# A change to a kernel

A Trainium2 kernel in raw Bass. Each change is traced through the code before it is run; then its result is given, and at the end why.

## The inputs

From the reference program:

~~~python
D_MODEL = 1024
BATCH = 1
SEQ = 256
DEPTH = 2
GRID_W = 64
CTX_LEN = 256
EPS = 1e-6
F_FLOOR = 1e-20
N_MOD = 6
HG_WIDTH = 512
HG_HEADS = 4
HG_DIM = HG_WIDTH // HG_HEADS
CHUNK = 16
SC_WIDTH = 512
SC_HALF = SC_WIDTH // 2
CONV_W = 3
IN_COLS = 5 * HG_WIDTH + 3 * SC_WIDTH
SPLITS = tuple(HG_WIDTH * i for i in range(1, 6)) + (5 * HG_WIDTH + SC_WIDTH, 5 * HG_WIDTH + 2 * SC_WIDTH)
PEER_HEADS = 8
PEER_QDIM = 256
PEER_HALF = PEER_QDIM // 2
N_KEYS = 128
N_EXPERTS = N_KEYS * N_KEYS
PEER_TOPK = 16
PEER_BLOCK = 128
DEPTH_2 = 4
N_MIXERS = 3
N_META = 16
NORM_EPS = 1e-6
FOX_HEADS = 16
FOX_HEAD_DIM = D_MODEL // FOX_HEADS
FOX_Q_BLOCK = 128
FOX_IN = 4 * D_MODEL + FOX_HEADS
GLA_HEADS = 4
GLA_DK = D_MODEL // 2 // GLA_HEADS
GLA_DV = D_MODEL // GLA_HEADS
GLA_GATE_RANK = 16
GLA_GATE_NORMALIZER = 16.0
GLA_CHUNK = 64
GLA_QK = GLA_HEADS * GLA_DK
GLA_V = GLA_HEADS * GLA_DV
GLA_IN = 2 * GLA_QK + 2 * GLA_V + GLA_GATE_RANK
GDN_HEADS = 8
GDN_DK = 128
GDN_DV = 128
def setup_inputs(seed=0):
    out = dict(first_inputs(seed))
    for name, value in second_inputs(seed + 1).items():
        if name != "x":
            out[name + "_2"] = value
    return out
def setup_inputs(seed=0):
    import zlib
    import numpy as np
    out = dict(_drawn_inputs(seed))
    spreads = {}
    factors = {'ctx': 2.673,
     'c_ctx': 3.692,
     'fox_q_gain_2': 8.0,
     'fox_k_gain_2': 8.0,
     'gla_o_gain_2': 4.93,
     'gdn_o_gain_2': 7.38}
    for name, (base, spread) in spreads.items():
        noise = np.random.default_rng([zlib.crc32(name.encode()), seed]).standard_normal(out[name].shape)
        drawn = base * np.exp(spread * noise) if base else spread * noise
        out[name] = __import__('jax').numpy.asarray(drawn.astype(out[name].dtype))
    for name, factor in factors.items():
        out[name] = (out[name] * factor).astype(out[name].dtype)
    return out
~~~

## The kernel

This version passes the check below. Parts that the changes do not touch are left out, as marked.

~~~python
import numpy as np
from collections import namedtuple
from contextlib import ExitStack, contextmanager
import concourse.bass as bass
from concourse import mybir
from concourse.alu_op_type import AluOpType as ALU
F32 = mybir.dt.float32
F32R = mybir.dt.float32r
I32 = mybir.dt.int32
U32 = mybir.dt.uint32
ACT = mybir.ActivationFunctionType
AX = mybir.AxisListType.X
P = 128
D = 1024
KD = D // P
EPS = 1e-6
SEQ = 256
TWO = 2 * SEQ
DEPTH = 2
HG_HEADS = 4
GRID_W = 64
# ... lines 22 to 25 left out
LEVELS = 7
# ... lines 27 to 39 left out
def small_columns():
    at = 0
# ... lines 42 to 51 left out
def const_columns():
    at = 0
# ... lines 54 to 59 left out
def constants():
# ... lines 61 to 71 left out
    put("decay_incl", np.where(i[:, None] > i[None, :], NEG, 0.0))
    put("decay_strict", np.where(i[:, None] < i[None, :], 1.0, 0.0))
    both = np.zeros((P, LEVELS + 1, P), np.int32)
    fwd = np.zeros((P, LEVELS, P), np.float32)
    for l in range(LEVELS):
        m = 1 << l
        same = (i[:, None] // (2 * m)) == (i[None, :] // (2 * m))
        left = (i // m) % 2 == 0
        fwd[:, l] = same & left[:, None] & ~left[None, :]
        both[:, l] = same & (left[:, None] != left[None, :])
    both[:, LEVELS] = np.eye(P)
    both[:, LEVELS - 1] += both[:, LEVELS]
    put("fwd", fwd.reshape(P, -1))
# ... lines 85 to 90 stand in the diff
@contextmanager
def stage(k, name, signals):
    k.stages += 1
    sems = [k.nc.alloc_semaphore(f"{name}_{s}_{k.stages}") for s in signals.split()]
    settle(k, 2)
    k.signals.append(sems)
    with k.nc.Block() as block:
        yield block, namedtuple("Signals", signals)(*sems)
def settle(k, kept):
# ... lines 100 to 104 left out
def sbuf(k, es, name, shape, dtype=F32):
    k.stages += 1
    return es.enter_context(k.nc.sbuf_tensor(f"{name}_{k.stages}", shape, dtype))
class Order:
    def __init__(self, eng, sem):
        self.eng, self.sem, self.n = eng, sem, 0
    def __call__(self, ins):
        self.n += 1
        ins.then_inc(self.sem, 1)
        self.eng.wait_ge(self.sem, self.n)
def fill(k, pe, n, bank):
    for _ in range(n):
# ... lines 117 to 145 left out
def load_unit(k, sp, u):
    if u < len(k.units):
        src, n = k.units[u]
        sp.dma_start(k.ring[:, u % RING, 0:n], src).then_inc(k.landed[u % RING], 16)
class Norm:
# ... lines 151 to 158 left out
        self.bank = k.bank[BANKS - 1][:, 0:T]
    def done(self, s):
# ... lines 161 to 164 left out
    def act_root(self, act, s):
        act.wait_ge(s.sum, 1)
        act.activation(self.rstd[:, :], self.bank, ACT.Ln, scale=1.0 / D, bias=self.k.eps[:, 0:1]).then_inc(s.logged, 1)
        act.wait_ge(s.logged, 1)
        act.activation(self.rstd[:, :], self.rstd[:, :], ACT.Exp, scale=-0.5).then_inc(s.root, 1)
    def act_shift(self, act, s, c):
        if self.shift is not None:
            act.wait_ge(s.scaled, c + 1)
            for (t0, n, g), (_, _, b) in zip(self.gain(c), self.shift(c)):
                part = self.out[:, c, t0:t0 + n]
# ... lines 175 to 186 left out
    def dve_scale(self, dve, s, c):
# ... lines 188 to 195 left out
        last.then_inc(s.scaled, 1)
# ... lines 197 to 201 left out
        def _(sp):
            sp_side(sp, s)
        @block.scalar
        def _(act):
            norm.act_squares(act, s)
            norm.act_root(act, s)
        @block.tensor
        def _(pe):
            norm.pe_sum(pe, s)
        @block.vector
        def _(dve):
            norm.dve_add(dve, s)
            for c in range(KD):
                norm.dve_scale(dve, s, c)
# ... lines 216 to 222 left out
        for _ in range(2):
# ... lines 224 to 234 left out
def stream(k, name, outs, x, evict, signals="", gain=None, norm=None, split_x=None, ahead=True, tables=False,
           pe_side=nothing, act_side=nothing, dve_side=nothing, tail=3, pool_side=None, sp_side=None, sp_end=None):
    first, n_units = k.used, sum(o[0] for o in outs)
    k.used += n_units
    k.done += n_units
    made_from, k.made = k.made, min(len(k.units), k.used + (SPLIT - 1 if ahead else 0))
# ... lines 241 to 258 left out
    before = lambda u: evicted[u - 1] if u > 0 else 0
    def width(u):
        return k.units[u][1]
    with ExitStack() as es, stage(k, name, "x_high x_low took squares added sum logged root scaled shifted " + signals) as (block, s):
# ... lines 263 to 273 left out
        def _(sp):
            if sp_side is not None:
                sp_side(sp, s)
            for u in range(made_from, made_to):
                sp.wait_ge(k.low_made, count(u))
                load_unit(k, sp, u + RING)
            if sp_end is not None:
                sp_end(sp, s)
        if pool_side is not None:
            @block.gpsimd
            def _(pool):
                pool_side(pool, s)
        @block.tensor
        def _(pe):
# ... lines 288 to 294 left out
            for u, (c, j) in enumerate(unit_of):
# ... lines 296 to 300 left out
                for i in range(min(KD, KT - j * KD)):
# ... lines 302 to 304 left out
                    cols = slice(i * m, (i + 1) * m)
# ... lines 306 to 323 left out
        def _(act):
            made = made_from
# ... lines 326 to 364 left out
        def _(dve):
            made = made_from
# ... lines 367 to 409 left out
def copy(k, eng, out, in_):
    if eng is k.nc.scalar:
        return eng.copy(out, in_)
    return eng.tensor_copy(out, in_)
def transpose_chunks(k, name, jobs):
    groups = [jobs[i:i + 4] for i in range(0, len(jobs), 4)]
    with stage(k, name, "turned act_took dve_took") as (block, s):
        @block.tensor
        def _(pe):
            for g, group in enumerate(groups):
                if g >= BANKS:
                    pe.wait_ge((s.act_took, s.dve_took)[g % 2], (g - BANKS) // 2 + 1)
                for i, (out, in_) in enumerate(group):
                    m, n = in_.shape
                    last = pe.transpose(k.bank[g % BANKS][0:n, i * P:i * P + m], in_, k.ident[0:m, 0:m])
                last.then_inc(s.turned, 1)
        def take(eng, mine, took):
            for g, group in enumerate(groups):
                if g % 2 == mine:
                    eng.wait_ge(s.turned, g + 1)
                    for i, (out, in_) in enumerate(group):
                        m, n = in_.shape
                        last = copy(k, eng, out, k.bank[g % BANKS][0:n, i * P:i * P + m])
                    last.then_inc(took, 1)
        @block.scalar
        def _(act):
            take(act, 0, s.act_took)
        @block.vector
        def _(dve):
            take(dve, 1, s.dve_took)
def modulation(k):
    with ExitStack() as es:
# ... lines 442 to 445 left out
            def _(act):
                act.activation(cond[:, :, 0], k.small("c_ctx"), ACT.Silu)
                act.activation(cond[:, :, 1], k.small("c"), ACT.Silu).then_inc(s.done, 1)
                act.wait_ge(s.done, 1)
                act.copy(parts[:, :, 0, :], cond[:, :, :]).then_inc(s.high, 1)
            @block.vector
            def _(dve):
                dve.wait_ge(s.high, 1)
                dve.tensor_tensor(parts[:, :, 1, :], cond[:, :, :], parts[:, :, 0, :].bitcast(F32), ALU.subtract)
        n_units, first = DEPTH * 48, k.used
        n_groups = n_units // 4
        k.used += n_units
        with stage(k, "modulate", "w_high w_low took turned added multiplied") as (block, s):
            rows = sbuf(k, es, "rows", [4, 2, 4 * P])
# ... lines 460 to 462 left out
            def _(sp):
                for u in range(n_units):
                    sp.wait_ge(s.w_low, u + 1)
                    load_unit(k, sp, u + RING)
            @block.tensor
            def _(pe):
                def turn(g):
                    pe.wait_ge(s.took, g + 1)
                    if g >= 2:
                        pe.wait_ge(s.added, g - 1)
                    for i in range(4):
                        last = pe.matmul(k.bank[4 + g % 2][:, 2 * i:2 * i + 2], rows[:, g % 2, i * P:(i + 1) * P], fold,
                                         start=True, stop=True)
                    last.then_inc(s.turned, 1)
# ... lines 477 to 502 left out
            def _(dve):
                def take(g):
                    dve.wait_ge(s.turned, g + 1)
                    l, c = divmod(4 * g, 48)
                    bias = k.small("b_mod")[:, 4 * g:4 * g + 4].unsqueeze(2).broadcast_to([P, 4, 2])
                    dve.tensor_tensor(k.mods[:, l, c:c + 4, :], k.bank[4 + g % 2][:, 0:8].rearrange("p (c q) -> p c q", q=2),
                                      bias, ALU.add).then_inc(s.added, 1)
# ... lines 510 to 518 left out
    with ExitStack() as es, stage(k, "bounds", "order exps subs") as (block, s):
# ... lines 520 to 524 left out
        def _(dve):
# ... lines 526 to 532 left out
            for l in range(DEPTH):
                dve.tensor_tensor(e[:, l, :], lb[:, l, :], top[:, :], ALU.subtract).then_inc(s.subs, 1)
            dve.wait_ge(s.exps, 1)
# ... lines 536 to 544 left out
        def _(act):
            load_tables(act)
            act.wait_ge(s.subs, 2)
            act.activation(e[:, :, :], e[:, :, :], ACT.Exp).then_inc(s.exps, 1)
def both_ways(gain):
    return lambda c: [(0, SEQ, gain(c)[:, 0:1]), (SEQ, SEQ, gain(c)[:, 1:2])]
def halves(ap, m, side):
    return ap.rearrange("p h (n two m) -> p h n two m", two=2, m=m)[:, :, :, side, :]
class HgrnSide:
    signals = "turned side_took sig gated fed logs order summed"
    def __init__(self, k, l, values, z, sums, low, gate):
        self.k, self.l, self.values, self.z, self.sums, self.low, self.gate = k, l, values, z, sums, low, gate
    def pe(self, pe, s):
        k = self.k
        for c in range(HG_HEADS):
# ... lines 560 to 565 left out
            last.then_inc(s.turned, 1)
    def act(self, act, s):
        k, l, z, sums, low = self.k, self.l, self.z, self.sums, self.low
        def gates(n):
# ... lines 570 to 572 left out
            act.activation(z[:, n, :], z[:, n, :], ACT.Sigmoid, scale=-1.0).then_inc(s.sig, 1)
            act.wait_ge(s.sig, n + 1)
            act.activation(sums[:, n, :], sums[:, n, :], ACT.Identity, scale=upper, bias=lower).then_inc(s.gated, 1)
# ... lines 576 to 580 left out
        def turned(c):
            act.wait_ge(s.turned, c + 1)
            act.copy(k.v[:, :, c * P:(c + 1) * P], k.bank[SIDE_BANKS[c % 2]][:, :].rearrange("p (i d) -> p i d", i=4)).then_inc(s.side_took, 1)
# ... lines 584 to 608 left out
    def dve(self, dve, s):
        k, sums, low = self.k, self.sums, self.low
        order = Order(dve, s.order)
        one = k.ones[:, 0:1].broadcast_to([P, SEQ])
        first, second = slice(0, SEQ), slice(SEQ, TWO)
# ... lines 614 to 623 left out
        def end(n):
            last = scan(n, second)
            if n >= HG_HEADS:
                order(last)
                order(dve.tensor_copy(k.back_total[:, n - HG_HEADS:n - HG_HEADS + 1], sums[:, n, TWO - 1:TWO]))
                order(dve.tensor_tensor(sums[:, n, :], low[:, n, :], sums[:, n, :], ALU.subtract))
# ... lines 630 to 632 left out
        for n in range(4):
            yield n + 9
            begin(n)
            end(n)
            yield n + 11
            feed(n + 4)
        for n in range(4, 8):
            yield 2 * n + 7
            begin(n)
# ... lines 642 to 711 stand in the diff
                if m == 0:
# ... lines 713 to 774 stand in the diff
        grow = sbuf(k, es, "grow", [P, 2, HG_HEADS, SEQ])
        sq = sbuf(k, es, "sq", [P, HG_HEADS * SEQ])
        rstd = sbuf(k, es, "rstd", [P, HG_HEADS * SEQ])
        @block.gpsimd
        def _(pool):
            conv.run(pool, s, from_state)
        @block.vector
        def _(dve):
            order = Order(dve, s.order)
            if from_state:
                for h in range(HG_HEADS):
                    last = dve.tensor_scalar(grow[:, 1, h, :], bc[:, 1, h, :], k.back_total[:, h:h + 1], None, ALU.add)
# ... lines 787 to 798 left out
        def _(act):
            if from_state:
                act.activation(grow[:, 0, :, :], bc[:, 0, :, :], ACT.Exp).then_inc(s.grown, 1)
                act.wait_ge(s.shifted, 1)
                act.activation(grow[:, 1, :, :], grow[:, 1, :, :], ACT.Exp).then_inc(s.grown, 1)
# ... lines 804 to 812 left out
            act.activation(rstd[:, :], rstd[:, :], ACT.Exp, scale=-0.5).then_inc(s.root, 1)
# ... lines 814 to 831 left out
def hgrn_states(k, s0, key, bc):
    with ExitStack() as es, stage(k, "states", "grown fed turned took summed") as (block, s):
        dec = sbuf(k, es, "dec", [P, 2, HG_HEADS, SEQ])
        turned = sbuf(k, es, "turned", [P, 2, 2, HG_HEADS, P])
        @block.scalar
        def _(act):
            for h in range(HG_HEADS):
                act.activation(dec[:, 0, h, :], bc[:, 0, h, :], ACT.Exp, scale=-1.0, bias=bc[:, 0, h, SEQ - 1:SEQ])
            act.activation(dec[:, 1, :, :], bc[:, 1, :, :], ACT.Exp, scale=-1.0).then_inc(s.grown, 1)
        @block.vector
        def _(dve):
            dve.wait_ge(s.grown, 1)
            dve.tensor_tensor(dec[:, :, :, :], dec[:, :, :, :], key[:, :, :, :], ALU.mult).then_inc(s.fed, 1)
            for n in range(4):
                dve.wait_ge(s.turned, n + 1)
                dve.tensor_copy(turned[:, n // 2, n % 2, :, :],
                                k.bank[n][:, :].rearrange("p (h d) -> p h d", h=HG_HEADS)).then_inc(s.took, 1)
            dve.wait_ge(s.summed, 1)
            for d in range(2):
                dve.tensor_copy(k.state[:, d, :, :], k.bank[4 + d][:, :].rearrange("p (h d) -> p h d", h=HG_HEADS))
        @block.tensor
        def _(pe):
            fill(k, pe, 12, 0)
            pe.wait_ge(s.fed, 1)
            for n in range(4):
# ... lines 857 to 859 left out
                last.then_inc(s.turned, 1)
# ... lines 861 to 867 left out
class ShortConv:
# ... lines 869 to 874 left out
    def run(self, pool, s, from_state):
# ... lines 876 to 881 left out
        for tap in (0, 2):
            order(pool.tensor_tensor(product[:, :, :], u[:, :, :], weights(tap), ALU.mult))
            for c in (slice(0, 2), slice(2, 4)):
                step = GRID_W if self.grid and c.start == 2 else 1
                rows = SEQ // GRID_W if self.grid and c.start == 0 else 1
# ... lines 887 to 889 left out
                near, far = slice(0, width - step), slice(step, width)
# ... lines 891 to 905 left out
def token_mixer_1(k, l, norm):
    with ExitStack() as es:
        proj = sbuf(k, es, "proj", [P, 28, TWO])
        H = k.H
        last_layer = l == DEPTH - 1
        outs = [(1, P, 0, TWO)] * 12 + [(1, P, SEQ, SEQ) if last_layer else (1, P, 0, TWO)] * 20
        with ExitStack() as inner:
            values = sbuf(k, inner, "values", [P, HG_HEADS, TWO])
            open_weights(k, inner)
            def evict(dve, c, bank, s):
                t0, n = outs[c][2:]
                at = c if c < 8 else c - 4
                return dve.tensor_copy(values[:, c - 8, :] if c in range(8, 12) else proj[:, at, t0:t0 + n], bank[:, 0:n])
            gate = lambda c: proj[:, 12 + c, outs[16 + c][2]:TWO]
            side = HgrnSide(k, l, values, proj[:, 0:8, :], H, proj[:, 20:28, :], gate)
            stream(k, "w_in", outs, H[:, :, :], evict, norm=norm, ahead=False, tables=True, signals=side.signals,
                   pe_side=side.pe, act_side=side.act, dve_side=side.dve)
        for n, s0 in enumerate((0, SEQ)):
            part = lambda c: proj[:, c:c + 4, s0:s0 + SEQ]
            both = lambda ap: ap[:, 0:8, s0:s0 + SEQ].rearrange("p (d h) t -> p d h t", d=2)
            bc, key = both(H), both(proj)
            with ExitStack() as inner:
                att = sbuf(k, inner, "att", [P, 2, HG_HEADS, SEQ])
# ... lines 929 to 935 left out
SLOTS = 8
class Choice:
    def __init__(self, k, es):
        self.k = k
        self.keys = sbuf(k, es, "subkeys", [P, 2 * PEER_HEADS, N_KEYS])
# ... lines 941 to 943 left out
        self.where = sbuf(k, es, "where", [P, 2, TOPK], U32)
# ... lines 945 to 949 left out
        self.part = sbuf(k, es, "part", [P, 2, TOPK], U32)
        self.part_f = sbuf(k, es, "part_f", [P, 2, TOPK])
        self.hot = sbuf(k, es, "hot", [P, 2, TOPK, TOPK])
        self.index = sbuf(k, es, "index", [P, 2, TOPK])
        self.steps = 0
    def choose(self, dve, s, g):
        full = [P, TOPK, TOPK]
        i, h = divmod(g, PEER_HEADS)
        best, where, where_f, cand, top, pos = self.best, self.where, self.where_f, self.cand, self.top, self.pos
        part, part_f, hot, index = self.part, self.part_f, self.hot, self.index
        pair = lambda ap: [ap[:, c, :] for c in range(2)]
# ... lines 961 to 1026 left out
def peer(k, a, l, tiles, norm):
    H = k.H
# ... lines 1029 to 1068 left out
        rows = sbuf(k, es, "rows", [P, SLOTS - 2, 2 * D])
# ... lines 1070 to 1078 left out
        keys, scores, expert, top, lowest = choice.keys, choice.scores, choice.expert, choice.top, choice.lowest
# ... lines 1080 to 1107 left out
            def turn(i):
                pe.wait_ge(s.out_rows, i + 1)
                if i + 1 < NT:
                    pe.wait_ge(s.took, 4 * (i + 2))
                for c in range(KD):
                    last = pe.transpose(k.bank[6 + c // 4][:, (c % 4) * P:(c % 4 + 1) * P], out_rows[:, c * P:(c + 1) * P], k.ident)
                last.then_inc(s.turned, 1)
# ... lines 1115 to 1144 left out
            def exps(g):
                if g > 0:
                    act.wait_ge(s.spread, g)
                act.activation(top[:, g % 4, :], top[:, g % 4, :], ACT.Exp, bias=lowest[:, g % 4:g % 4 + 1],
                               accum_out=total[:, g % 4:g % 4 + 1]).then_inc(s.grown, 1)
# ... lines 1150 to 1261 left out
    bank = lambda c: k.bank[SIDE_BANKS[(job + c) % 2]]
# ... lines 1263 to 1297 left out
        def _(pe):
            for n in range(len(chunks)):
                pe.wait_ge(s.squares, n + 1)
                if n >= BANKS:
                    pe.wait_ge(s.logged, n - BANKS + 1)
                pe.matmul(k.bank[n % BANKS][:, 0:T2], ones, sq[:, n, :], start=True, stop=True).then_inc(s.summed, 1)
            pe.wait_ge(s.logged, len(chunks) - BANKS + 1)
            fill(k, pe, 20, 0)
        @block.vector
        def _(dve):
            for n in range(0, len(chunks), 2):
                dve.wait_ge(s.root, n // 2 + 1)
                x, c = chunks[n]
                dve.scalar_tensor_tensor(out=x[:, c:c + 2, :], in0=x[:, c:c + 2, :], scalar=sets[n // KD][1], in1=rstd[:, n:n + 2, :],
                                         op0=ALU.mult, op1=ALU.mult).then_inc(s.normed, 1)
            if gated is not None:
                out, gate = gated
                dve.wait_ge(s.normed, len(chunks) // 2)
                dve.tensor_tensor(out, sets[0][0], gate, ALU.mult)
def fox(k, a, j, gain):
    H = k.H
# ... lines 1319 to 1398 left out
def fox_attention(k, q, kk, v, gate, f):
    H = k.H
    steps = []
    for g in range(4):
        steps += [("last", g), ("pair", 2 * g), ("pair", 2 * g + 1)]
    NS = len(steps)
    rows_of = [1 if kind == "last" else 2 for kind, _ in steps]
# ... lines 1406 to 1419 left out
        def score_bank(n, r):
            return k.bank[2 * (n % 2) + r]
# ... lines 1422 to 1432 left out
        def _(pool):
            for ap in (end_high, end_low):
                pool.tensor_copy(ap[:, :, :], k.causal[:, 0:P].unsqueeze(1).broadcast_to([P, KD, P])).then_inc(s.cleared, 1)
            pool.tensor_copy(c_rows[:, :], k.causal[:, 0:1].broadcast_to([P, T2])).then_inc(s.cleared, 1)
            pool.tensor_copy(pick_last[:, :], k.causal[:, 0:1].broadcast_to([P, 4 * P])).then_inc(s.cleared, 1)
# ... lines 1438 to 1596 left out
def gla(k, a, gain):
    H = k.H
# ... lines 1599 to 1606 left out
        att = sbuf(k, es, "att", [P, 3, NH, T2])
# ... lines 1608 to 1719 left out
    steps = [("diag", 0)] + [("level", l) for l in range(LEVELS)] + [("cross", 0), ("cross", 1)]
    with ExitStack() as es, stage(k, "gla_attend", "apart decayed scaled scored took order") as (block, s):
        dif = sbuf(k, es, "dif", [P, 2, NH, T2])
        kh = sbuf(k, es, "kh", [P, 2, NH, T2])
        qh = sbuf(k, es, "qh", [P, 2, NH, T2])
# ... lines 1725 to 1742 left out
        def _(pool):
            for j in range(1, len(steps)):
                view, middle, near, far = spans(*steps[j])
                if j >= 3:
                    pool.wait_ge(s.scaled, j - 1)
                out = dif[:, j % 2, :, :]
                pool.tensor_tensor(view(out, 0), middle(b[:, :, :]).broadcast_to(near), view(b[:, :, :], 0), ALU.subtract)
                pool.tensor_tensor(view(out, 1), view(b[:, :, :], 1), middle(b[:, :, :]).broadcast_to(far), ALU.subtract).then_inc(s.apart, 1)
        @block.scalar
        def _(act):
            for j in range(1, len(steps)):
                view, *_ = spans(*steps[j])
                act.wait_ge(s.apart, j)
                d = dif[:, j % 2, :, :]
                for side in range(2):
                    last = act.activation(view(d, side), view(d, side), ACT.Exp)
                last.then_inc(s.decayed, 1)
# ... lines 1760 to 1816 left out
def gdn(k, a, gain):
    H = k.H
    NH = GDN_HEADS
    with ExitStack() as es:
        qkv = sbuf(k, es, "qkv", [P, 24, T2])
        gate = sbuf(k, es, "gate", [P, NH, T2])
        rows = sbuf(k, es, "rows", [NH, 7, T2])
# ... lines 1824 to 1912 left out
        with ExitStack() as es2:
            A, U, X, XT = (sbuf(k, es2, n, [P, NH, T2]) for n in ("A", "U", "X", "XT"))
# ... lines 1915 to 1927 left out
def gdn_prepare(k, qkv, rows, A, U, X, XT, qg, last_decay, column, kT, vT, grow):
# ... lines 1929 to 1934 left out
    with ExitStack() as es, stage(k, "gdn_prepare", "ready expd lned order sums high low cleared columns coled rowed eyes filled act_took dve_took") as (block, s):
        tmp = sbuf(k, es, "tmp", [NH, 2, T2])
        ea = sbuf(k, es, "ea", [NH, 1])
        sums = sbuf(k, es, "sums", [64, 2, T2], F32R)
        pick, minus = (sbuf(k, es, n, [64, NH], F32R) for n in ("pick", "minus"))
        eye = sbuf(k, es, "eye", [P, P], F32R)
        later = sbuf(k, es, "later", [P, P], F32R)
        fade, both = X, XT
        took = (s.dve_took, s.act_took)
        @block.gpsimd
        def _(pool):
            pool.tensor_copy(sums[:, :, :], k.causal[0:64, 0:1].unsqueeze(1).broadcast_to([64, 2, T2])).then_inc(s.cleared, 1)
            for i, (t0, n) in enumerate(TILES2):
                cols = slice(t0, t0 + n)
                pool.wait_ge(s.act_took, 6 * i + 6)
                pool.tensor_tensor(qg[:, :, cols], q[:, :, cols], grow[:, :, cols], ALU.mult)
# ... lines 1951 to 2021 left out
        def _(pe):
# ... lines 2023 to 2025 left out
            for j, (what, i, g) in enumerate(jobs):
# ... lines 2027 to 2036 left out
                for h in range(4):
                    hh = 4 * g + h
                    at = slice(h * P, h * P + n)
# ... lines 2040 to 2056 left out
def gdn_inverse(k, U, X, XT, Z):
    NH = GDN_HEADS
    levels = lambda i: LEVELS if TILES2[i][1] == P else 4
    steps = [(l, i, g) for l in range(LEVELS) for i in range(3) for g in range(2) if l < levels(i)]
    at = {step: j for j, step in enumerate(steps)}
    part = lambda ap, i, g: ap[0:TILES2[i][1], 4 * g:4 * g + 4, TILES2[i][0]:TILES2[i][0] + TILES2[i][1]]
    one = lambda ap, i, h: ap[0:TILES2[i][1], h, TILES2[i][0]:TILES2[i][0] + TILES2[i][1]]
    final = lambda l, i: l == levels(i) - 1
    FIRST = sum(l == 0 for l, _, _ in steps)
    with ExitStack() as es, stage(k, "gdn_inverse", "masked lower copied joined took turned back") as (block, s):
# ... lines 2067 to 2075 left out
        def _(pool):
            for j, (l, i, g) in enumerate(steps):
                n = TILES2[i][1]
                if l == 1:
                    pool.wait_ge(s.took, at[0, i, g] + 1)
                elif l > 1:
                    pool.wait_ge(s.lower, at[l - 1, i, g] + 1 - FIRST)
                mask = k.fwd[0:n, l, 0:n].unsqueeze(1).broadcast_to([n, 4, n])
                pool.tensor_tensor(part(UM, i, g), part(U, i, g), mask, ALU.mult).then_inc(s.masked, 1)
        @block.tensor
        def _(pe):
# ... lines 2087 to 2118 left out
            def turn(j):
# ... lines 2120 to 2129 left out
            NS = len(steps)
# ... lines 2131 to 2138 left out
        def _(act):
# ... lines 2140 to 2151 left out
            NS = len(steps)
# ... lines 2153 to 2169 left out
def gdn_steps(k, qkv, A, XT, qg, last_decay, column, kT, vT, gate, o, state, R, new):
    NH = GDN_HEADS
    kk = qkv[:, NH:2 * NH, :]
    with ExitStack() as es, stage(k, "gdn_steps", "took_state scaled rest solved new mixed updated kept faded out") as (block, s):
        four = lambda ap, g: ap[:, 4 * g:4 * g + 4, :]
        @block.tensor
        def _(pe):
            for i, (t0, n) in enumerate(TILES2):
                cols = slice(t0, t0 + n)
# ... lines 2179 to 2210 left out
        def _(dve):
            for i, (t0, n) in enumerate(TILES2):
                if i > 0:
                    for g in range(2):
                        dve.wait_ge(s.took_state, 3 * (i - 1) + g + 1)
                        col = column[0:n, i, 2, 4 * g:4 * g + 4].unsqueeze(2).broadcast_to([n, 4, P])
                        dve.tensor_tensor(four(R, g)[0:n], heads4(k.bank[g], n, P), col, ALU.mult).then_inc(s.scaled, 1)
                    for g in range(2):
                        dve.wait_ge(s.scaled, 2 * (i - 1) + g + 1)
                        dve.tensor_tensor(four(R, g)[0:n], vT[0:n, i, 4 * g:4 * g + 4, :], four(R, g)[0:n], ALU.subtract).then_inc(s.rest, 1)
                    if i == 1:
                        dve.wait_ge(s.took_state, 3 * i)
                        dve.tensor_tensor(state[:, :, :], state[:, :, :], last_decay[:, :].unsqueeze(2).broadcast_to([P, NH, P]), ALU.mult).then_inc(s.faded, 1)
# ... lines 2224 to 2235 left out
        def _(act):
            act.activation(gate[:, :, :], gate[:, :, :], ACT.Silu)
            for i, (t0, n) in enumerate(TILES2):
                for g in range(2):
                    act.wait_ge(s.mixed, 2 * i + g + 1)
                    act.copy(four(o, g)[:, :, t0:t0 + n], heads4(k.bank[4 + g], P, n)).then_inc(s.out, 1)
def swiglu(k, gain, t0=0, out=None):
    T = T2 - t0
    with ExitStack() as es:
# ... lines 2245 to 2252 left out
        def make_low(dve, j, s):
            dve.wait_ge(s.high, j + 1)
            dve.tensor_tensor(low[:, j, :], hidden[:, j % 3, :], high[:, j, :].bitcast(F32), ALU.subtract).then_inc(s.low, 1)
# ... lines 2256 to 2269 left out
        def act_side(act, s):
            for j in range(KF + 1):
# ... lines 2272 to 2275 left out
                if j >= 1:
                    act.wait_ge(s.hidden, j)
                    act.copy(high[:, j - 1, :], hidden[:, (j - 1) % 3, :]).then_inc(s.high, 1)
# ... lines 2279 to 2281 left out
def join_blocks(k, a):
    def sp_side(sp, s):
        sp.dma_start(k.Y[:, :, 0:META], a.meta).then_inc(s.loaded, 16)
        sp.wait_ge(s.loaded, 16)
    g = k.small("final_g")
    rms_norm(k, "final", k.X[:, :, SEQ:TWO], SEQ, lambda c: [(0, SEQ, g[:, c:c + 1])], k.Y[:, :, META:T2], sp_side)
def second_block(k, a, out):
    gain = lambda name, i: k.small(name)[:, i * KD:(i + 1) * KD]
    for i in range(4):
        before = gain("norm_mix_2", i)
# ... lines 2292 to 2296 left out
def build(nc, a, out, debug=None):
    k = Program(nc)
    with ExitStack() as es:
        k.small_sb = sbuf(k, es, "small", [P, N_SMALL])
        k.const_sb = sbuf(k, es, "const", [P, N_CONST])
        both = sbuf(k, es, "both", [P, LEVELS + 1, P], I32)
# ... lines 2303 to 2312 left out
        k.back_total = sbuf(k, es, "back_total", [P, HG_HEADS])
        k.qgain = sbuf(k, es, "qgain", [P, 1])
        k.eps = sbuf(k, es, "eps", [P, 1])
        k.one = sbuf(k, es, "one", [P, 1])
        k.bank = [es.enter_context(nc.psum_tensor(f"bank{i}", [P, 512], F32)) for i in range(BANKS)]
        k.small = lambda name: k.small_sb[:, SMALL[name][0]:SMALL[name][0] + SMALL[name][1]]
        k.const = lambda name: k.const_sb[:, CONST[name][0]:CONST[name][0] + CONST[name][1]]
        k.ident, k.ones, k.ones64, k.causal = (k.const(n) for n in ("ident", "ones", "ones64", "causal"))
        k.fwd = k.const("fwd").rearrange("p (l n) -> p l n", l=LEVELS)
        k.both = both
        k.landed = [nc.alloc_semaphore(f"landed{i}") for i in range(RING)]
        k.unit_done = nc.alloc_semaphore("unit_done")
        k.high_made = nc.alloc_semaphore("high_made")
# ... lines 2326 to 2331 stand in the diff
                for dst, src in ((k.small_sb[:, :], a.small), (k.const_sb[:, :], a.const), (both[:, :, :], a.both),
                                 (k.fox_b[:, :], a.fox_b), (k.gdn_ab[:, :], a.gdn_ab), (k.alpha[:, :], a.gla_w_alpha2_2[0]), (k.X[:, :, :], a.tokens)):
                    sp.dma_start(dst, src).then_inc(s.loaded, 16)
                for u in range(RING):
                    load_unit(k, sp, u)
                sp.wait_ge(s.loaded, 16 * 7)
            @block.vector
            def _(dve):
                dve.memset(k.eps[:, :], EPS)
                dve.memset(k.one[:, :], 1.0)
# ... lines 2342 to 2349 left out
        for _ in range(3):
# ... lines 2351 to 2353 left out
def weights(w, cols=None):
# ... lines 2355 to 2359 left out
def narrow(w):
    w = np.asarray(w)
    *lead, K, n = w.shape
    d = len(lead)
    return np.ascontiguousarray(w.reshape(*lead, K // P, P, n).transpose(*range(d), d + 1, d, d + 2).reshape(*lead, P, K // P * n))
def lay_out(i):
    A = {}
    i = {n: np.asarray(v) for n, v in i.items()}
    small = np.empty((P, N_SMALL), np.float32)
    twice = lambda v: np.concatenate([v, v], axis=-1)
    for name, (at, n) in SMALL.items():
        v = twice(i[name]) if name.startswith("fox_") else i[name]
        small[:, at:at + n] = features(v)
# ... lines 2373 to 2378 stand in the diff
    A["tokens"] = fm(np.concatenate([i["ctx"][0], i["x"][0]]))
    A["meta"] = fm(i["meta_tokens_2"])
    for name in ("w_mod", "w_in", "w_out", "peer_wq", "w_gate_up_2", "w_down_2", "fox_w_out_2", "gla_w_out_2", "gdn_w_out_2"):
        A[name] = weights(i[name])
    for name, n, extra in (("fox_w_in_2", 4 * D, "fox_w_f"), ("gla_w_in_2", 3 * D, "gla_w_a"), ("gdn_w_in_2", 4 * D, "gdn_w_ab")):
        A[name] = weights(i[name][:, :, :n])
        over = i[name][:, :, n:]
        A[extra] = np.stack([narrow(over[:, :, c:c + 8]) for c in (0, 8)], 1) if extra == "gdn_w_ab" else narrow(over)[:, None]
    A["gla_w_alpha2_2"] = np.ascontiguousarray(i["gla_w_alpha2_2"])
    sk = i["peer_subkeys"]
    A["peer_subkeys"] = np.ascontiguousarray(sk.reshape(DEPTH, 2 * PEER_HEADS, N_KEYS, P).transpose(0, 3, 1, 2))
    for l in range(DEPTH):
        A[f"peer_uv{l}"] = np.concatenate([i["peer_u"][l], i["peer_v"][l]], axis=1)
# ... lines 2392 to 2396 left out
def kernel(**inputs):
# ... lines 2398 to 2400 left out
    A = lay_out(inputs)
# ... lines 2402 to 2407 left out
~~~

## The check

Each version is built for the chip and then run in the instruction-level simulator with its race detector on. The run must end, and the outputs must be finite and agree with the reference within bounds. A version can fail by a data race, a semaphore race, a deadlock, NaN or inf, wrong values, a read of memory that it has not written, or a refusal by the build. The simulator fills memory that was never written with NaN and refuses most reads of bytes that still belong to an earlier tile. The race detector takes semaphore waits and drains, with what follows from them, as order. Queue order serves between TensorE's matmuls and transposes, except in the row-tile case below; on another engine it does not order a compute instruction's write after an earlier compute instruction's read, whatever the distance. It also counts as data races, when nothing orders them, two engines on one PSUM bank and 32-partition quadrant, reads included; two matmuls from different row tiles of one tiling mode into one bank and quadrant; and two Pool instructions in which different Q7 cores both read or both write the same 16 partitions, the cores being counted from each operand's start partition. A wait on an engine's compute instruction covers its earlier compute instructions. Most reads of SBUF or PSUM bytes last written under another tensor's name are refused, padding included.

## Change 1, to the kernel above

~~~diff
--- before.py
+++ after.py
@@ -85,6 +85,19 @@
     put("iota", np.arange(TOPK)[None, :])
     put("fold", (i[:, None] % 2) == np.arange(2)[None, :])
     return c, both.reshape(P, -1)
+STEP_COLUMNS = 10 * (P // 2) + 2 * P
+def level_steps():
+    out = []
+    t = np.arange(P)
+    for m in (2, 4, 8, 16, 32, 64):
+        n = P // 2 if m < P // 2 else P
+        for d in range(2):
+            c = np.arange(n)
+            mid = c // (2 * m) * 2 * m + (m - 1 if d == 0 else m)
+            sign = np.where((c // m) % 2 == d, -1.0, 1.0)
+            row = t[:, None] % n
+            out.append(sign * ((row == c).astype(np.float32) - (row == mid)))
+    return np.concatenate(out, 1).astype(np.float32)
 class Program:
     def __init__(self, nc):
         self.nc, self.stages, self.used, self.done, self.signals = nc, 0, 0, 0, []
@@ -642,70 +655,154 @@
             yield 2 * n + 8
             end(n)
 def hgrn_attention(k, q, key, bc, att):
-    levels = [0, P, 1, 2, P // 2, 4, 8, 32, 16]
-    by_bias, by_pool = (P, P // 2, 32), [2, 4, 8, 16]
-    bank_of = {0: 0, P // 2: 0, P: 1, 1: 2, 2: 3, 4: 1, 8: 2, 32: 3, 16: 1}
-    bank_free = {4: 1, 8: 2, 32: 3, 16: 5}
-    taken = [P, 1, 2, P // 2, 4, 8, 32, 16]
+    HALF = P // 2
+    levels = [1, 0, HALF, P, 2, 4, 8, 32, 16]
+    by_product = [HALF, 2, 4, 8, 32, 16]
+    pair_of = {1: 0, 0: 1, HALF: 1, P: 0, 2: 1, 4: 0, 8: 1, 32: 0, 16: 1}
+    taken = [HALF, 2, 4, 8, 32, 16]
     NS = len(levels)
     at = {m: n for n, m in enumerate(levels)}
-    with ExitStack() as es, stage(k, "attend", "middles neighbours apart decayed scaled scored took") as (block, s):
+    rows_of = (slice(0, HALF), slice(HALF, P))
+    with ExitStack() as es, stage(k, "attend", "loaded middles neighbours turned rows apart exped decayed scaled scored first cross took") as (block, s):
         dif = sbuf(k, es, "dif", [P, 3, 2, HG_HEADS, SEQ])
         kh = sbuf(k, es, "kh", [P, 2, HG_HEADS, SEQ])
         qh = sbuf(k, es, "qh", [P, 2, HG_HEADS, SEQ])
-        minus = sbuf(k, es, "minus", [P, 2, HG_HEADS, 7])
+        minus = sbuf(k, es, "minus", [P, 2, HG_HEADS, 1])
+        bT = sbuf(k, es, "bT", [P, 2, HG_HEADS, 2, P])
+        steps = sbuf(k, es, "steps", [P, STEP_COLUMNS])
         shape = lambda m: [P, HG_HEADS, SEQ // (2 * m), m]
-        first_middle = {P: 0, P // 2: 1, 32: 3}
         def middle(d, m):
             b = bc[:, d, :, :]
             return halves(b, m, 0)[:, :, :, m - 1:m] if d == 0 else halves(b, m, 1)[:, :, :, 0:1]
-        def far_apart(eng, m, d):
-            far = 1 - d
-            return eng.tensor_tensor(halves(dif[:, at[m] % 3, d, :, :], m, far), halves(bc[:, d, :, :], m, far), middle(d, m).broadcast_to(shape(m)), ALU.subtract)
-        def near_apart(eng, m, d):
-            return eng.tensor_tensor(halves(dif[:, at[m] % 3, d, :, :], m, d), middle(d, m).broadcast_to(shape(m)), halves(bc[:, d, :, :], m, d), ALU.subtract)
-        @block.gpsimd
-        def _(pool):
-            for m in by_pool:
-                if at[m] >= 3:
-                    pool.wait_ge(s.scaled, at[m] - 2)
-                for d in range(2):
-                    near_apart(pool, m, d)
-                    last = far_apart(pool, m, d)
-                last.then_inc(s.apart, 1)
+        def step(m, d):
+            if m == HALF:
+                return steps[:, 10 * HALF + d * P:10 * HALF + (d + 1) * P]
+            c = (2 * (m.bit_length() - 2) + d) * HALF
+            return steps[:, c:c + HALF]
+        def dif_bank(n):
+            return k.bank[4 + n]
+        def score_bank(m, i):
+            return k.bank[2 * pair_of[m] + i]
+        @block.sync
+        def _(sp):
+            sp.dma_start(steps[:, :], k.steps).then_inc(s.loaded, 16)
+        @block.tensor
+        def _(pe):
+            def turn():
+                for n in range(4):
+                    d, pair = divmod(n, 2)
+                    for j in range(4):
+                        h, i = 2 * pair + j // 2, j % 2
+                        last = pe.transpose(dif_bank(n)[:, j * P:(j + 1) * P], bc[:, d, h, i * P:(i + 1) * P], k.ident)
+                    last.then_inc(s.turned, 1)
+            def apart(m):
+                before = by_product.index(m)
+                for n in range(4):
+                    d, pair = divmod(n, 2)
+                    if before == 0:
+                        pe.wait_ge(s.rows, 4)
+                    else:
+                        pe.wait_ge(s.exped, 4 * (before - 1) + n + 1)
+                    for j in range(4):
+                        h, i = 2 * pair + j // 2, j % 2
+                        out = dif_bank(n)[:, j * P:(j + 1) * P]
+                        if m == HALF:
+                            last = pe.matmul(out, bT[:, d, h, i, :], step(m, d), start=True, stop=True)
+                        else:
+                            for r, rows in enumerate(rows_of):
+                                last = pe.matmul(out[:, rows], bT[rows, d, h, i, :], step(m, d)[rows, :], start=True, stop=True)
+                    last.then_inc(s.apart, 1)
+            def score(n):
+                m = levels[n]
+                pe.wait_ge(s.scaled, n + 1)
+                if m == P:
+                    pe.wait_ge(s.first, 1)
+                elif m == 2:
+                    pe.wait_ge(s.took, 1)
+                elif m == 4:
+                    pe.wait_ge(s.cross, 1)
+                elif m not in (1, 0, HALF):
+                    pe.wait_ge(s.took, taken.index(m) - 1)
+                ks, qs = kh[:, n % 2, :, :], qh[:, n % 2, :, :]
+                for i in range(2):
+                    bank = score_bank(m, i)
+                    for h in range(HG_HEADS):
+                        if m == P:
+                            last = pe.matmul(bank[:, h * P:(h + 1) * P], ks[:, h, i * P:(i + 1) * P], qs[:, h, (1 - i) * P:(2 - i) * P], start=True, stop=True)
+                            continue
+                        for side, rows in enumerate(rows_of):
+                            other = (1 - side if m == HALF else side) * HALF
+                            last = pe.matmul(bank[rows, h * P + other:h * P + other + HALF], ks[:, h, i * P + side * HALF:i * P + (side + 1) * HALF],
+                                             qs[:, h, i * P + other:i * P + other + HALF], start=True, stop=True)
+                last.then_inc(s.scored, 1)
+            turn()
+            pe.wait_ge(s.loaded, 16)
+            apart(HALF)
+            score(at[1])
+            score(at[0])
+            apart(2)
+            score(at[HALF])
+            score(at[P])
+            apart(4)
+            score(at[2])
+            apart(8)
+            score(at[4])
+            apart(32)
+            score(at[8])
+            apart(16)
+            score(at[32])
+            score(at[16])
         @block.scalar
         def _(act):
-            for n, m in enumerate(levels):
-                if m == 0:
-                    continue
-                if m in by_bias:
-                    if n >= 3:
-                        act.wait_ge(s.scaled, n - 2)
-                    act.wait_ge(s.middles, 1)
-                    for d in range(2):
-                        for h in range(HG_HEADS):
-                            for block_at in range(0, SEQ, 2 * m):
-                                mid = block_at + (m - 1 if d == 0 else m)
-                                c = first_middle[m] + block_at // (2 * m)
-                                for side in range(2):
-                                    cols = slice(block_at + side * m, block_at + (side + 1) * m)
-                                    near = side == d
-                                    last = act.activation(dif[:, n % 3, d, h, cols], bc[:, d, h, cols], ACT.Exp, scale=-1.0 if near else 1.0,
-                                                          bias=bc[:, d, h, mid:mid + 1] if near else minus[:, d, h, c:c + 1])
-                    last.then_inc(s.decayed, 1)
-                elif m == 1:
-                    act.wait_ge(s.neighbours, 1)
-                    for d in range(2):
-                        part = halves(dif[:, n % 3, d, :, :], m, 1 - d)
-                        last = act.activation(part, part, ACT.Exp)
-                    last.then_inc(s.decayed, 1)
-                else:
-                    act.wait_ge(s.apart, by_pool.index(m) + 1)
-                    act.activation(dif[:, n % 3, :, :, :], dif[:, n % 3, :, :, :], ACT.Exp).then_inc(s.decayed, 1)
+            def exps(m):
+                n = at[m]
+                if n >= 3:
+                    act.wait_ge(s.scaled, n - 2)
+                for b in range(4):
+                    d, pair = divmod(b, 2)
+                    act.wait_ge(s.apart, 4 * by_product.index(m) + b + 1)
+                    act.activation(dif[:, n % 3, d, 2 * pair:2 * pair + 2, :], dif_bank(b)[:, :].rearrange("p (h t) -> p h t", h=2),
+                                   ACT.Exp).then_inc(s.exped, 1)
+            def cross():
+                n = at[P]
+                act.wait_ge(s.scaled, n - 2)
+                act.wait_ge(s.middles, 1)
+                for d in range(2):
+                    for h in range(HG_HEADS):
+                        mid = P - 1 if d == 0 else P
+                        for side in range(2):
+                            cols = slice(side * P, (side + 1) * P)
+                            near = side == d
+                            last = act.activation(dif[:, n % 3, d, h, cols], bc[:, d, h, cols], ACT.Exp, scale=-1.0 if near else 1.0,
+                                                  bias=bc[:, d, h, mid:mid + 1] if near else minus[:, d, h, 0:1])
+                last.then_inc(s.decayed, 1)
+            def take(m, done):
+                act.wait_ge(s.scored, at[m] + 1)
+                for i in range(2):
+                    data = score_bank(m, i)[:, :].rearrange("p (h t) -> p h t", h=HG_HEADS)
+                    t = 1 - i if m == P else i
+                    last = act.copy(att[:, i, :, t * P:(t + 1) * P], data)
+                last.then_inc(done, 1)
+            for n in (1, 3):
+                act.wait_ge(s.turned, n + 1)
+                d, pair = divmod(n, 2)
+                act.copy(bT[:, d, 2 * pair:2 * pair + 2, :, :], dif_bank(n)[:, :].rearrange("p (h i t) -> p h i t", h=2, i=2)).then_inc(s.rows, 1)
+            act.wait_ge(s.neighbours, 1)
+            for d in range(2):
+                part = halves(dif[:, at[1] % 3, d, :, :], 1, 1 - d)
+                last = act.activation(part, part, ACT.Exp)
+            last.then_inc(s.decayed, 1)
+            exps(HALF)
+            take(1, s.first)
+            cross()
+            exps(2)
+            take(P, s.cross)
+            for m in (4, 8, 32, 16):
+                exps(m)
         @block.vector
         def _(dve):
-            def factors(n):
-                m = levels[n]
+            def factors(m):
+                n = at[m]
                 if n >= 2:
                     dve.wait_ge(s.scored, n - 1)
                 ks, qs = kh[:, n % 2, :, :], qh[:, n % 2, :, :]
@@ -713,62 +810,55 @@
                     dve.tensor_tensor(ks, key[:, 0, :, :], key[:, 1, :, :], ALU.add)
                     dve.tensor_copy(qs, q).then_inc(s.scaled, 1)
                     return
-                dve.wait_ge(s.decayed, n)
+                if m == 1:
+                    dve.wait_ge(s.decayed, 1)
+                elif m == P:
+                    dve.wait_ge(s.decayed, 2)
                 for d in range(2):
+                    if m in by_product:
+                        dve.wait_ge(s.exped, 4 * by_product.index(m) + 2 * d + 2)
                     if m == 1:
                         dve.tensor_copy(halves(ks, m, d), halves(key[:, d, :, :], m, d))
                     else:
                         dve.tensor_tensor(halves(ks, m, d), halves(key[:, d, :, :], m, d), halves(dif[:, n % 3, d, :, :], m, d), ALU.mult)
-                for d in range(2):
                     last = dve.tensor_tensor(halves(qs, m, 1 - d), halves(q, m, 1 - d), halves(dif[:, n % 3, d, :, :], m, 1 - d), ALU.mult)
                 last.then_inc(s.scaled, 1)
             def take(m):
                 dve.wait_ge(s.scored, at[m] + 1)
+                if m == HALF:
+                    dve.wait_ge(s.first, 1)
                 for i in range(2):
-                    data = k.bank[2 * bank_of[m] + i][:, :].rearrange("p (h t) -> p h t", h=HG_HEADS)
-                    own = att[:, i, :, i * P:(i + 1) * P]
-                    if m == P:
-                        last = dve.tensor_copy(att[:, i, :, (1 - i) * P:(2 - i) * P], data)
-                    elif m == 1:
-                        last = dve.tensor_copy(own, data)
-                    else:
-                        mask = k.both[:, m.bit_length() - 1, :].unsqueeze(1).broadcast_to([P, HG_HEADS, P])
-                        last = dve.copy_predicated(own, mask, data)
+                    data = score_bank(m, i)[:, :].rearrange("p (h t) -> p h t", h=HG_HEADS)
+                    mask = k.both[:, m.bit_length() - 1, :].unsqueeze(1).broadcast_to([P, HG_HEADS, P])
+                    last = dve.copy_predicated(att[:, i, :, i * P:(i + 1) * P], mask, data)
                 last.then_inc(s.took, 1)
                 dve.wait_ge(s.took, taken.index(m) + 1)
-            for m in by_bias:
-                for d in range(2):
-                    c = first_middle[m]
-                    last = dve.tensor_scalar(minus[:, d, :, c:c + SEQ // (2 * m)].unsqueeze(3), middle(d, m), -1.0, None, ALU.mult)
+            for d in range(2):
+                far = halves(dif[:, at[1] % 3, d, :, :], 1, 1 - d)
+                last = dve.tensor_tensor(far, halves(bc[:, d, :, :], 1, 1 - d), middle(d, 1).broadcast_to(shape(1)), ALU.subtract)
+            last.then_inc(s.neighbours, 1)
+            for n in (0, 2):
+                dve.wait_ge(s.turned, n + 1)
+                d, pair = divmod(n, 2)
+                dve.tensor_copy(bT[:, d, 2 * pair:2 * pair + 2, :, :], dif_bank(n)[:, :].rearrange("p (h i t) -> p h i t", h=2, i=2)).then_inc(s.rows, 1)
+            for d in range(2):
+                last = dve.tensor_scalar(minus[:, d, :, :].unsqueeze(3), middle(d, P), -1.0, None, ALU.mult)
             last.then_inc(s.middles, 1)
-            for d in range(2):
-                last = far_apart(dve, 1, d)
-            last.then_inc(s.neighbours, 1)
+            factors(1)
             factors(0)
-            for n in range(1, NS):
-                factors(n)
-                if levels[n - 1] != 0:
-                    take(levels[n - 1])
-            take(levels[NS - 1])
-        @block.tensor
-        def _(pe):
-            for n, m in enumerate(levels):
-                pe.wait_ge(s.scaled, n + 1)
-                if m in bank_free:
-                    pe.wait_ge(s.took, bank_free[m])
-                for i in range(2):
-                    t = 1 - i if m == P else i
-                    for h in range(HG_HEADS):
-                        bank = k.bank[2 * bank_of[m] + i]
-                        if m == P // 2:
-                            for side in range(2):
-                                keys = slice(side * m, (side + 1) * m)
-                                last = pe.matmul(bank[keys, h * P + (1 - side) * m:h * P + (2 - side) * m], kh[:, n % 2, h, i * P + side * m:i * P + (side + 1) * m],
-                                                 qh[:, n % 2, h, i * P + (1 - side) * m:i * P + (2 - side) * m], start=True, stop=True)
-                        else:
-                            last = pe.matmul(bank[:, h * P:(h + 1) * P], kh[:, n % 2, h, i * P:(i + 1) * P], qh[:, n % 2, h, t * P:(t + 1) * P],
-                                             start=True, stop=True)
-                last.then_inc(s.scored, 1)
+            factors(HALF)
+            factors(P)
+            take(HALF)
+            factors(2)
+            factors(4)
+            take(2)
+            factors(8)
+            take(4)
+            factors(32)
+            take(8)
+            factors(16)
+            take(32)
+            take(16)
 def hgrn_outputs(k, s0, q, gate, key, bc, att, from_state, out, conv):
     with ExitStack() as es, stage(k, "outputs", "shifted grown fed mixed squares sums logged root order conv") as (block, s):
         conv.place(es)
@@ -2326,6 +2416,7 @@
         k.low_made = nc.alloc_semaphore("low_made")
         k.stored = nc.alloc_semaphore("stored")
         k.units = plan_weights(a)
+        k.steps = a.steps
         with stage(k, "load", "loaded") as (block, s):
             @block.sync
             def _(sp):
@@ -2373,6 +2464,7 @@
     A["small"] = small
     const, both = constants()
     A["const"], A["both"] = const, both.reshape(P, LEVELS + 1, P)
+    A["steps"] = level_steps()
     A["fox_b"] = np.ascontiguousarray(i["fox_b_f_2"].T)
     A["gdn_ab"] = np.ascontiguousarray(np.concatenate([i["gdn_a_log_2"], i["gdn_dt_bias_2"]]).T)
     fm = lambda x: np.ascontiguousarray(x.T.reshape(KD, P, -1).transpose(1, 0, 2))
~~~

### Trace

1. The hunks in order.
 - `level_steps` adds a [128, 896] matrix: five levels × 2 directions × 64 columns, then 2 × 128.
 - `hgrn_attention` header: new level order, `pair_of`, `taken` and `rows_of`; `minus` shrinks, `bT` is 8192 bytes per partition and `steps` 3584.
 - The Pool block goes. SP loads `steps`. A new TensorE program has `turn`, `apart` into banks 4-7 and `score` into banks 0-3.
 - ScalarE: copies to `bT`, `exps` out of PSUM, `cross`, and two takes.
 - VectorE: new waits and order for `factors` and `take`.
 - The old TensorE block goes. `k.steps` and `A["steps"]` are plumbed in.

2. Is the `steps` matrix laid out as `step` reads it? `c = (2 * (m.bit_length() - 2) + d) * HALF` gives index 0 for m=2, 1 for 4, 2 for 8, 3 for 16 and 4 for 32. The last starts at 512 or 576, and HALF starts at 640. The generator appends 2, 4, 8, 16, 32, 64 in that order and totals 896. For d=0, left columns have sign -1, so the product is middle minus b; right columns give b minus middle. With `row = t % 64`, rows 64-127 repeat the pattern locally. The values agree with the old subtractions.

3. Do the bytes of `steps` and `bT` exist before they are read? `pe.wait_ge(s.loaded, 16)` covers the DMA. `pe.wait_ge(s.rows, 4)` needs two increments from ScalarE (n=1, 3) and two from VectorE (n=0, 2), each after its `turned` count. `bT` is full by then, and banks 4-7 have been read. The plumbing from `A` to `a.steps` is in left-out lines.

4. Can TensorE and the others lock?
 - First trips: neighbours 1 leads to decayed 1, `factors(1)` gives scaled 1, and `factors(0)` gives scaled 2, so scores 1 and 0 run. `exps(HALF)` needs apart 1..4 and makes exped 1..4, which releases `apart(2)`.
 - `factors(HALF)` needs scored 1 and exped 2, 4. `cross` needs scaled 1 and middles 1 and makes decayed 2. `factors(P)` needs scored 2.
 - Middle trip: `score(at[2])` needs scaled 5 and took 1. VectorE runs `take(HALF)` at scored 3, then `factors(2)` at exped 8. `apart(4)` needs only exped 5..8.
 - Later: m=8 waits for took 2, 32 for took 3, 16 for took 4. Each belongs to the take of the previous user of its bank pair: 2, 4, 8.
 - The last score, 16, needs scaled 9 and `factors(16)`, which follows `take(8)`. No cycle appears.

5. Are slots of `dif`, `kh` and `qh` reused safely? `cross` writes slot 0 (n=3) after scaled 1, which ends the m=1 reads. `exps(2)` writes slot 1 after scaled 2, and `exps(16)` writes slot 2 after scaled 6. `factors(n)` waits for `scored, n - 1`, which is the score of n-2 in the same slot. These are closed.

6. Does `score` collide with itself? For m other than P it writes `bank[rows, ...]` with partitions 0-63 and then 64-127. Its operands `ks[:, ...]` and `qs[:, ...]` span all 128 contraction rows. These are column tiles in disjoint quadrants with one row tile, which may share a bank.

7. What does the m=1 take copy outside its own blocks? `take(1, s.first)` copies all 128 × 128 per head, while m=1 writes only the diagonal 64-blocks. The rest is the bank's earlier content. `take(HALF)` then replaces both off-diagonal blocks and the identity through `both[:, 6]`, after `dve.wait_ge(s.first, 1)`. Level 0 and HALF share pair 1 and fill complementary blocks, so their shared take is right. That suspicion does not produce wrong values, given finite earlier content in the same bank tensors.

8. Does `apart` respect PSUM rules? For HALF it uses `bT[:, d, h, i, :]`, K=128, a single row tile. For m=2, the first such call, the code is `for r, rows in enumerate(rows_of): last = pe.matmul(out[:, rows], bT[rows, d, h, i, :], step(m, d)[rows, :], ...)`.
 - With n=0, j=0, r=0: stationary from partitions 0-63, moving from partitions 0-63, output partitions 0-127 of bank 4, columns 0-63.
 - With r=1: stationary and moving from partitions 64-127, output partitions 0-127 of bank 4, columns 64-127.
 - The row tile comes from the operands' start partition, so these are row tiles 0 and 64 of one 64-row mode. Both touch all four quadrants of bank 4.

9. Does something order that pair? The only waits in `apart` stand before the `j` loop (`s.exped`), and the only increment is after it. Nothing stands between r=0 and r=1, nor between r=1 of one j and r=0 of the next. Queue order is excluded across row tiles. The Trainium skill's PSUM page says two TensorE writes from different row tiles of one tiling mode into one bank × quadrant raise the collision, and must be kept apart by software. Disjoint columns therefore do not help. The pattern repeats 8 matmuls per bank, four banks, five levels.

10. Other engine pairs on PSUM. ScalarE reads banks 4-7 while TensorE fills the next bank. `apart` rewrites bank n only after its `exped` increment. ScalarE takes from banks 0-1 while VectorE takes from 2-3, and score P waits `s.first`. m=4 waits `s.cross` before banks 0-1, while m=2 waits took 1 before banks 2-3. These pairs are ordered.

11. Legality and space. DVE and ScalarE read PSUM and write fp32 SBUF, TensorE operands are in SBUF, and matched start partitions 0 and 64 are permitted. N is at most 128. The stage adds about 11 KiB; the total cannot be formed from the printed lines.

12. Weighing. The unsynchronised row-tile pair in `apart(2)` occurs on every schedule, early in the first attention stage. No deadlock, unwritten read or wrong value was found ahead of it. The forecast is a data race on bank 4, a PSUM bank conflict between two matmuls of different row tiles.

Verdict before the run: it fails with a data race (chance of passing: 5 in 100).

### Result

The version failed with a data race.

~~~text
PsumBankConflict: PSUM bank conflict (core 0): PE WRITE(bank4) and the earlier PE WRITE(bank4) both use PSUM bank 4, partitions 0-31, and nothing orders them: the earlier instruction is PE instruction #1363 and engine PE is only synchronized with PE instructions through #1318. PSUM collision: two Tensor Engine matmuls from different row tiles (stationary operands at SBUF partitions 0 and 64, tiling mode 64x128) write the same PSUM bank quadrant (partitions 0-127 and 0-127) without ordering. The PE array runs different row tiles of one tiling mode concurrently; on trn2 this is NRT error 1004 (PSUM_COLLISION) at 4 or more fp32 columns per matmul and silently wrong sums at 1-2 columns.
Prior Instruction I-3113 :  PE Matmult wait:S[attend_exped_41]>=1 out=[dt.float32@bank4_set:[[512, 128], [1, 64]]] in=[dt.float32@steps_47_set:[[896, 64], [1, 64]], dt.float32@bT_46_set:[[2048, 64], [1, 128]]] start_tensor_calc=True stop_tensor_calc=True tile_size=(64, 128) tile_position=(0, 0) 
Current Instruction I-3114 :  PE Matmult out=[dt.float32@bank4_set+64:[[512, 128], [1, 64]]] in=[dt.float32@steps_47_set+57344:[[896, 64], [1, 64]], dt.float32@bT_46_set+131072:[[2048, 64], [1, 128]]] start_tensor_calc=True stop_tensor_calc=True tile_size=(64, 128) tile_position=(64, 0) 
~~~

## Trying a fix

Steps 8 and 9 found this fault. Instructions I-3113 and I-3114 are the r=0 and r=1 matmuls of `apart(2)` on bank 4, at tile positions (0, 0) and (64, 0). A repair must give each row tile its own bank; `score` uses full-row operands and needs no change.

~~~diff
--- before.py
+++ after.py
@@ -699,17 +699,17 @@
                 before = by_product.index(m)
                 for n in range(4):
-                    d, pair = divmod(n, 2)
+                    d, r = divmod(n, 2)
+                    rows = rows_of[r]
                     if before == 0:
                         pe.wait_ge(s.rows, 4)
                     else:
                         pe.wait_ge(s.exped, 4 * (before - 1) + n + 1)
-                    for j in range(4):
-                        h, i = 2 * pair + j // 2, j % 2
-                        out = dif_bank(n)[:, j * P:(j + 1) * P]
+                    for j in range(2 * HG_HEADS):
+                        h, i = divmod(j, 2)
+                        out = dif_bank(n)[:, j * HALF:(j + 1) * HALF]
                         if m == HALF:
-                            last = pe.matmul(out, bT[:, d, h, i, :], step(m, d), start=True, stop=True)
+                            last = pe.matmul(out, bT[:, d, h, i, :], step(m, d)[:, rows], start=True, stop=True)
                         else:
-                            for r, rows in enumerate(rows_of):
-                                last = pe.matmul(out[:, rows], bT[rows, d, h, i, :], step(m, d)[rows, :], start=True, stop=True)
+                            last = pe.matmul(out, bT[rows, d, h, i, :], step(m, d)[rows, :], start=True, stop=True)
                     last.then_inc(s.apart, 1)
             def score(n):
@@ -760,7 +760,7 @@
                     act.wait_ge(s.scaled, n - 2)
                 for b in range(4):
-                    d, pair = divmod(b, 2)
+                    d, r = divmod(b, 2)
                     act.wait_ge(s.apart, 4 * by_product.index(m) + b + 1)
-                    act.activation(dif[:, n % 3, d, 2 * pair:2 * pair + 2, :], dif_bank(b)[:, :].rearrange("p (h t) -> p h t", h=2),
+                    act.activation(halves(dif[:, n % 3, d, :, :], HALF, r), dif_bank(b)[:, :].rearrange("p (h i t) -> p h i t", h=HG_HEADS, i=2),
                                    ACT.Exp).then_inc(s.exped, 1)
             def cross():
~~~

Each bank now holds one direction and one 64-column half: four heads × two blocks × 64 columns fill its 512. Below HALF, only one row tile writes it. HALF keeps K=128, split by output columns. Counts stay at four `apart` and `exped` increments per level, and `factors` still waits for both banks of a direction. SBUF use is unchanged. The main risks are a faulty index in the new view and later faults hidden by the early stop. Chance of passing: 83 in 100.

The patched version passed the check.

The run confirms the cure in the simulator; the patched version was not run on a chip. Separate banks are one repair, so the "must" in the try is too strict: a semaphore wait on the earlier row tile's matmul before the later one would also order the pair. That repair was not run. The patch adds no wait, and the counts of `apart` and `exped` stay. It gives up the neighbouring issue of the two row tiles: a bank's eight matmuls of one tile now precede the other tile's. `HALF` takes 32 matmuls of 64 columns in place of 16 of 128. No other printed place needs the mend.

## Why change 1 failed

The rule, in both the message and the Trainium skill's PSUM page, is that different row tiles of one tiling mode may not write one bank and quadrant unordered. Disjoint columns do not excuse it. Before the change VectorE, Pool and ScalarE formed the differences in SBUF, and the score matmuls contracted over all 128 rows, so no two row tiles met in a bank.

A chip would be harmed too: at 64 columns per matmul the skill page and the message give error 1004. That is not run here.

The trace in hindsight. Steps 8 and 9 decided it, and both hold: the pair in `apart(2)` and the missing wait between its matmuls. Recounted: 8 matmuls per bank and call, four banks, five levels; 896 columns in `steps`. The feed of `a.steps` in step 3 rested on left-out lines, and step 7 assumed finite earlier content in the banks of level 1. The patched version keeps both places and passed, so in the simulator those doubts close, as do the lock check of step 4 and the space check of step 11. Nothing there is shown for a chip.

To carry over. When a TensorE contraction is split into matmuls whose operands start at different partitions, compare the output banks and quadrants of all matmuls from different row tiles of one tiling mode that no wait orders. Disjoint columns and queue order do not keep them apart; separate banks, separate quadrants or a wait on the earlier matmul do.
